# A change to a kernel

A Trainium2 kernel in Tile. Each change is traced through the code before it is run; then its result is given, and at the end why.

## The inputs

From the reference program:

~~~python
D_MODEL = 1024
BATCH = 1
SEQ = 256
DEPTH = 2
N_META = 16
CHUNK = 128
PAD = CHUNK
ROPE_THETA = 10000.0
EPS = 1e-6
LB_FLOOR = 1e-30
RET_HEADS = 4
RET_DK = 128
RET_DV = 256
HG_HEADS = 8
HG_DK = 128
HG_DV = 128
DA_HEADS = 8
DA_DH = 64
DA_DV = 2 * DA_DH
N_BRANCH = 3
BRANCH_WIDTH = 1024
D_FF = 2816
CONV_W = 3
Q_BLOCK = 128
MASK_VALUE = -1e30
RET_QK_W = RET_HEADS * RET_DK
RET_V_W = RET_HEADS * RET_DV
HG_K_W = HG_HEADS * HG_DK
HG_V_W = HG_HEADS * HG_DV
DA_QK_W = DA_HEADS * 2 * DA_DH
DA_V_W = DA_HEADS * DA_DV
IN_SPLITS = (RET_QK_W, RET_QK_W, RET_V_W, RET_V_W, HG_K_W, HG_K_W, HG_V_W, HG_V_W, DA_QK_W, DA_QK_W, DA_V_W, N_BRANCH * D_MODEL)
IN_WIDTH = sum(IN_SPLITS)
F32 = jnp.float32
kernel_name = 'hybrid_retention_hgrn2_diffattn_block'
_drawn_inputs = setup_inputs
def setup_inputs(seed: int = 0) -> dict:
    key = jax.random.key(seed)
    ks = jax.random.split(key, 16)
    def nrm(k, shape, scale):
        return jax.random.normal(k, shape, F32) * scale
    return {
        'x': nrm(ks[0], (BATCH, SEQ, D_MODEL), 1.0),
        'meta': nrm(ks[1], (N_META, D_MODEL), 1.0),
        'norm_mix_g': 1.0 + nrm(ks[2], (DEPTH, D_MODEL), 0.02),
        'w_in': nrm(ks[3], (DEPTH, D_MODEL, IN_WIDTH), D_MODEL ** -0.5),
        'w_branch': nrm(ks[4], (DEPTH, N_BRANCH, BRANCH_WIDTH, D_MODEL), BRANCH_WIDTH ** -0.5),
        'w_out': nrm(ks[5], (DEPTH, D_MODEL, D_MODEL), D_MODEL ** -0.5),
        'hg_lb': nrm(ks[6], (DEPTH, HG_K_W), 0.1),
        'da_lambda': nrm(ks[7], (DEPTH, 4, DA_DH), 0.1),
        'da_subln_g': 1.0 + nrm(ks[8], (DEPTH, DA_DV), 0.02),
        'norm_ffn_g': 1.0 + nrm(ks[9], (DEPTH, D_MODEL), 0.02),
        'w_ffn_in': nrm(ks[10], (DEPTH, D_MODEL, 2 * D_FF), D_MODEL ** -0.5),
        'ffn_conv_w': nrm(ks[11], (DEPTH, CONV_W, 2 * D_FF), CONV_W ** -0.5),
        'ffn_conv_b': nrm(ks[12], (DEPTH, 2 * D_FF), 0.01),
        'w_ffn_out': nrm(ks[13], (DEPTH, D_FF, D_MODEL), D_FF ** -0.5),
        'norm_final_g': 1.0 + nrm(ks[14], (D_MODEL,), 0.02),
    }
def setup_inputs(seed=0):
    import zlib
    import numpy as np
    out = dict(_drawn_inputs(seed))
    spreads = {}
    factors = {'da_subln_g': 4.753,
     'norm_ffn_g': 2.723,
     'ffn_conv_b': 5.683,
     'norm_final_g': 8.311,
     'hg_lb': 8.0}
    for name, (base, spread) in spreads.items():
        noise = np.random.default_rng([zlib.crc32(name.encode()), seed]).standard_normal(out[name].shape)
        drawn = base * np.exp(spread * noise) if base else spread * noise
        out[name] = __import__('jax').numpy.asarray(drawn.astype(out[name].dtype))
    for name, factor in factors.items():
        out[name] = (out[name] * factor).astype(out[name].dtype)
    return out
~~~

## The kernel

This version passes the check below. Parts that the changes do not touch are left out, as marked.

~~~python
import bisect
import heapq
import math
from contextlib import ExitStack
import numpy as np
import concourse.bass as bass
import concourse.tile as tile
from concourse import mybir
F32 = mybir.dt.float32
F32R = mybir.dt.float32r
U8 = mybir.dt.uint8
AF = mybir.ActivationFunctionType
ALU = mybir.AluOpType
PSUM = bass.MemoryType.PSUM
ADD, SUB, MUL = ALU.add, ALU.subtract, ALU.mult
P = 128
DEPTH = 2
META = 16
SEQ = 256
T = META + SEQ
D = 1024
KD = D // P
FF = 2816
FK = FF // P
EPS = 1e-6
THETA = 10000.0
RET_HEADS, RET_DK = 4, 128
DA_DH = 64
MASKED = -1e30
LEVELS = (64, 32, 16, 8, 4, 2, 1)
TAIL = T - 2 * P
BANK = 512
CHUNK_TILES = 8
SLOTS = 14
LEAD = 6.0
MARGIN = 12.0
EARLY = 12.0
DEFER = 4
WARM = 11
MARKS = "+!*"
LATE = 3
BASE = {"rq": 0, "rk": 4, "rv": 8, "rg": 16, "hq": 24, "hf": 32, "hi": 40, "hg": 48,
        "dq": 56, "dk": 64, "dv": 72, "m0": 80, "m1": 88, "m2": 96}
def _pairs(name, lo, hi):
    return [(name, j) for j in range(lo, hi)]
ORDER = (
# ... lines 47 to 64 left out
    + [("*b2", 0), ("!da", 0)]
    + _pairs("m2", 0, 4) + _pairs("b2", 0, 4) + _pairs("wo", 0, 4) + _pairs("fi", 0, 22)
    + _pairs("fo", 0, 4)
)
def _ktiles(name):
    return FK if name == "fo" else KD
def _turns(li):
    pairs = [x for x in ORDER if x[0][0] not in MARKS]
    if li == DEPTH - 1:
        pairs = [x for x in pairs if x[0] != "fo"]
# ... lines 75 to 88 left out
STREAM = sum(2 * _ktiles(n) for n, _ in ORDER if n[0] not in MARKS)
def _rope_perm(d):
    out = []
    for q in range(d // 32):
        out += list(range(16 * q, 16 * q + 16))
        out += list(range(d // 2 + 16 * q, d // 2 + 16 * q + 16))
    return np.array(out)
def _columns(name, tile_):
    c = np.arange(tile_ * P, (tile_ + 1) * P)
    if name in ("rq", "rk"):
        return c[_rope_perm(128)]
    if name in ("dq", "dk"):
        p = _rope_perm(64)
        return c[np.concatenate([p, 64 + p])]
    return c
def _stream(w_in, w_branch, w_out, w_ffn_in, w_ffn_out):
    out = np.empty((DEPTH, STREAM, P, P), np.float32)
    for li in range(DEPTH):
        tiles = sum(_turns(li), [])
        for i, (name, j, k, f) in enumerate(tiles):
# ... lines 109 to 112 left out
            elif name == "wo":
                w, cols = w_out[li], _columns(name, 2 * j + f)
            elif name == "fi":
                w, cols = w_ffn_in[li], _columns(name, j + f * FK)
            else:
# ... lines 118 to 122 left out
def _rope_tables(d, reps):
    f = np.float32
    inv = f(THETA) ** (-np.arange(0, d, 2, dtype=f) / f(d))
    ang = np.arange(T, dtype=f)[None, :] * inv[:, None].astype(f)
    cos, sin = np.cos(ang).astype(f), np.sin(ang).astype(f)
    perm = _rope_perm(d)
    c = np.concatenate([cos, cos])[perm]
    s = np.concatenate([-sin, sin])[perm]
    return np.tile(c, (reps, 1)), np.tile(s, (reps, 1))
C_COS_R, C_SIN_R, C_COS_D, C_SIN_D, C_MASK, C_IDENT, C_OWN, C_DECT, C_FIRST, C_SUM, C_MAP, C_END = \
    np.cumsum([0, T, T, T, T, T, P, P, P, 4 * META, 4 * META, 2]).tolist()
def _constants():
# ... lines 135 to 142 left out
    def decay(keys, queries):
        gap = (queries[None, :] - keys[:, None]).astype(f)
        d = np.exp(lg[None, :, None] * np.maximum(gap, 0)[:, None, :]) * f(RET_DK ** -0.5)
        return np.where(gap[:, None, :] >= 0, d, 0).astype(f)
# ... lines 147 to 149 left out
    for i in range(2 * RET_HEADS):
        rows = slice(i * TAIL, (i + 1) * TAIL)
        c[rows, C_DECT + i * TAIL : C_DECT + (i + 1) * TAIL] = inside[:, i % RET_HEADS]
    hd, m, q = k[:, None] // (2 * META), k[:, None] // META % 2, k[:, None] % META
    to, key = k[None, : 4 * META] // META, k[None, : 4 * META] % META
# ... lines 155 to 157 left out
    def level(s, keys, queries):
        q, key = np.arange(queries)[None, :], np.arange(keys)[:, None]
        return ((key // (2 * s) == q // s) & (key % (2 * s) < s)).astype(f)
    def odd(keys, queries):
        return (np.arange(keys)[:, None] == 2 * np.arange(queries)[None, :] + 1).astype(f)
    def even(keys, queries):
        return (np.arange(keys)[:, None] == np.arange(queries)[None, :] // 2 * 2).astype(f)
    lev = np.zeros((P, 2 * 64 + 192), f)
    block = [level(s, 32, 16) for s in LEVELS[2:6]] + [odd(32, 16), even(32, 32)]
    lev[:, :112] = np.tile(np.concatenate(block, axis=1), (4, 1))
# ... lines 168 to 170 left out
S_GM, S_GF, S_LB, S_SUB, S_CW, S_CB, S_LAM, S_END = np.cumsum(
    [0, DEPTH * KD, DEPTH * KD, DEPTH * 8, DEPTH, DEPTH * 3 * 2 * FK, DEPTH * 2 * FK,
     DEPTH * 4 * DA_DH]).tolist()
def _small(norm_mix_g, norm_ffn_g, hg_lb, da_subln_g, ffn_conv_w, ffn_conv_b,
           da_lambda):
    def feat(a):
        a = a.reshape(-1, a.shape[-1] // P, P)
        return a.transpose(2, 0, 1).reshape(P, -1)
    parts = [feat(norm_mix_g), feat(norm_ffn_g), feat(hg_lb), feat(da_subln_g),
             feat(ffn_conv_w), feat(ffn_conv_b),
             np.broadcast_to(da_lambda.reshape(1, -1), (P, da_lambda.size))]
    return np.ascontiguousarray(np.concatenate(parts, axis=1))
def _layout(x, meta, norm_mix_g, w_in, w_branch, w_out, hg_lb, da_lambda, da_subln_g,
            norm_ffn_g, w_ffn_in, ffn_conv_w, ffn_conv_b, w_ffn_out, norm_final_g):
    h = np.concatenate([meta, x[0]], axis=0).T.reshape(KD, P, T).transpose(1, 0, 2)
    c, dec, lev = _constants()
    return {
        "h": np.ascontiguousarray(h).reshape(P, KD * T),
        "w": _stream(w_in, w_branch, w_out, w_ffn_in, w_ffn_out),
        "small": _small(norm_mix_g, norm_ffn_g, hg_lb, da_subln_g, ffn_conv_w,
                        ffn_conv_b, da_lambda),
        "const": c, "dec": dec, "lev": lev,
        "gl": np.ascontiguousarray(np.broadcast_to(norm_final_g.reshape(1, D), (P, D))),
    }
class _Op:
    __slots__ = ("engine", "run", "cost", "key", "func", "tiles", "need", "after", "ready")
    def __init__(self, engine, run, cost, key, func):
        self.engine, self.run, self.cost, self.key, self.func = engine, run, cost, key, func
        self.tiles, self.need, self.after, self.ready = set(), 0, [], 0.0
class _Plan:
    CROSS = 0.4
    FREE = 0.5
    SWITCH = 1.3
    SETS = {AF.Exp: "le", AF.Ln: "le", AF.Silu: "silu", AF.Sigmoid: "sigmoid"}
    def __init__(self, tc):
        self.tc, self.nc = tc, tc.nc
        self.ops, self.seen, self.tag, self.room = [], {}, {}, {}
        self.key = 0.0
        self.group = None
        self.psum = set()
        self.main = []
    def tile(self, pool, shape, dtype, tag, bufs, name):
        t = pool.tile(shape, dtype, tag=tag, name=name, bufs=bufs)
        n = t.tensor.name
        self.seen[n] = []
        if tag in ("main", "bank", "acc"):
            self.psum.add(n)
        self.tag[n] = tag
        self.room[tag] = bufs
        return t
    def _span(self, ap):
        step = ap.ap[0][0]
        lo = ap.offset % step
        hi = lo + 1 + sum((n - 1) * abs(s) for s, n in ap.ap[1:])
        if ap.tensor.name in self.psum:
            lo, hi = lo // BANK * BANK, -(-hi // BANK) * BANK
        return ap.tensor.name, lo, hi
    def add(self, engine, run, cost, outs, ins, func=None):
        op = _Op(engine, run, cost, self.key, func)
        deps = set()
        for aps, write in ((ins, False), (outs, True)):
            for ap in aps:
                n, lo, hi = self._span(ap)
                if n not in self.seen:
                    continue
                op.tiles.add(n)
                keep = []
                for e in self.seen[n]:
                    if e[0] < hi and lo < e[1] and (write or e[3]):
                        deps.add(e[2])
                        if write and lo <= e[0] and e[1] <= hi:
                            continue
                    keep.append(e)
                keep.append((lo, hi, op, write))
                self.seen[n] = keep
        deps.discard(op)
        op.need = len(deps)
        for d in deps:
            d.after.append(op)
        self.ops.append(op)
        if self.group is not None:
            self.group.append(op)
        return op
    def hold(self, *tiles):
        for t in tiles:
            self.ops[-1].tiles.add(t.tensor.name)
    def queue(self, first, last):
        first.need += 1
        last.after.append(first)
    def in_turn(self, ops):
        taken, last = {}, {}
        for op in ops:
            for n in sorted(op.tiles):
                tag = self.tag[n]
                if n in taken:
                    self.queue(op, taken[n])
                    continue
                taken[n] = op
                if last.get(tag, op) is not op:
                    self.queue(op, last[tag])
                last[tag] = op
    def spread(self, ops, a, b):
        total = sum(o.cost + 0.25 for o in ops)
        at = 0.0
        for o in ops:
            o.key = a + (b - a) * at / total
            at += o.cost + 0.25
    def order(self):
        times, mains = [m.key for m in self.main], set(self.main)
        for op in self.ops:
            i = bisect.bisect_right(times, op.key - EARLY) - 1
            if i >= 0 and op not in mains:
                self.queue(op, self.main[i])
        left = {}
# ... lines 285 to 294 left out
        def push(op):
            nonlocal count
            count += 1
            heapq.heappush(later[op.engine], (op.ready, count, op))
# ... lines 299 to 301 left out
        def start(op, t):
            want = {}
            for n in op.tiles:
                if n not in held:
                    want[self.tag[n]] = want.get(self.tag[n], 0) + 1
            for tag, k in want.items():
                if len(free[tag]) < k:
                    return None
                t = max(t, sorted(free[tag])[k - 1])
            return t
        def rank(op):
            late = 8.0 if op.func in self.SETS and self.SETS[op.func] != tables else 0.0
            return op.key + late
        self.end = engines
        self.busy = {e: 0.0 for e in engines}
        todo = len(self.ops)
        while len(out) < todo:
            best = None
            for e, t0 in engines.items():
                while later[e] and later[e][0][0] <= t0:
                    _, c, op = heapq.heappop(later[e])
                    now[e].append((c, op))
                found = None
                for c, op in now[e]:
                    t = start(op, t0)
                    if t is not None and (found is None or (t, rank(op), c) < found[:3]):
                        found = (t, rank(op), c, op)
                if later[e]:
                    t1 = later[e][0][0]
                    if found is None or t1 < found[0]:
                        found = (t1, 0.0, -1, None)
                if found is not None and (best is None or found[0] < best[0]):
                    best = found + (e,)
            if best is None:
# ... lines 336 to 341 left out
            cost = op.cost
            if op.func in self.SETS and self.SETS[op.func] != tables:
                tables = self.SETS[op.func]
                cost += self.SWITCH
# ... lines 346 to 348 left out
            for n in op.tiles:
                if n not in held:
                    held.add(n)
                    f = free[self.tag[n]]
# ... lines 353 to 360 left out
            for o in op.after:
                o.need -= 1
                o.ready = max(o.ready, done + (self.CROSS if o.engine != e else 0.0))
                if o.need == 0:
                    push(o)
            if op.run is not None:
                out.append(op)
            else:
                todo -= 1
        return out
    def issue(self):
        order = [None] + self.order()
        with self.tc.manual_schedule():
            for op in order:
                if op is None:
                    self.nc.scalar.preload_act_table_set("natural_log_exp_and_others")
                else:
                    op.run()
class _Engine:
    def __init__(self, plan, engine, name, fixed, each):
        self.plan, self.engine, self.name, self.fixed, self.each = plan, engine, name, fixed, each
    def __getattr__(self, method):
        f = getattr(self.engine, method)
        def call(*args, **kw):
            aps = [(k, x) for k, x in list(enumerate(args)) + list(kw.items()) if isinstance(x, bass.AP)]
            outs = [x for k, x in aps if k in (0, "out", "accum_out")]
            ins = [x for k, x in aps if k not in (0, "out", "accum_out")]
            n = math.prod(outs[0].shape[1:])
            cost = self.fixed + self.each * n
            if self.name == "act":
                cost += 0.093 * (len(aps) - 2) - (0.043 if ins[0].tensor.name in self.plan.psum else 0.0)
            elif self.name == "pool" and method != "memset":
                cost += 1.6e-3 * n
            if method == "reciprocal":
# ... lines 395 to 397 left out
            elif method == "transpose":
                cost = 0.11
            elif method == "matmul" and args[1].dtype == F32R:
                cost = max(0.107, n / 2400 + 0.003)
            elif method == "matmul":
# ... lines 403 to 407 left out
class _Weights:
    def __init__(self, plan, pool, w, act, dve, sp):
        self.plan, self.pool, self.w = plan, pool, w
        self.act, self.dve, self.sp = act, dve, sp
        self.used = 0
    def next(self):
        c, i = divmod(self.used, CHUNK_TILES)
        self.used += 1
        if i == 0:
            due = self.plan.key
            shape = [P, CHUNK_TILES * P]
            raw = self.plan.tile(self.pool, shape, F32, "wraw", 3, f"wraw{c}")
            hi = self.plan.tile(self.pool, shape, F32R, "whi", 4, f"whi{c}")
            lo = self.plan.tile(self.pool, shape, F32R, "wlo", 4, f"wlo{c}")
            self.plan.key = due - LEAD
            pieces = 1 if c > 1 else 2
            for p in range(pieces):
                n = CHUNK_TILES * P // pieces
                cols = slice(p * n, (p + 1) * n)
                self.sp.dma_start(raw[:, cols], self.w[c][:, cols])
                self.act.activation(hi[:, cols], raw[:, cols], AF.Copy)
                self.dve.tensor_tensor(out=lo[:, cols], in0=raw[:, cols], in1=hi[:, cols].bitcast(F32), op=SUB)
            self.plan.key = due
            self.cut = hi, lo
        hi, lo = self.cut
        return hi[:, i * P : (i + 1) * P], lo[:, i * P : (i + 1) * P]
    def chunk(self):
        for _ in range(CHUNK_TILES):
            self.next()
        return self.cut
def build(tc, a, depth=DEPTH, probe=None):
    with ExitStack() as ctx:
        plan = _Plan(tc)
        _trace(ctx, tc, plan, a, depth, probe or {})
        plan.issue()
    return plan
def _trace(ctx, tc, plan, a, depth, probe):
    nc = tc.nc
    act = _Engine(plan, nc.scalar, "act", 0.094, 0.833e-3)
    dve = _Engine(plan, nc.vector, "dve", 0.068, 1.042e-3)
    pe = _Engine(plan, nc.tensor, "pe", 0.0, 4 / 2400)
    pool = _Engine(plan, nc.gpsimd, "pool", 0.04, 0.85e-3)
    sync = _Engine(plan, nc.sync, "sp", 0.06, 4 / 360e3)
    act_queue = _Engine(plan, nc.scalar, "act", 0.06, 0.0)
    cp = ctx.enter_context(tc.tile_pool(name="cp", bufs=1))
    wp = ctx.enter_context(tc.tile_pool(name="wp", bufs=3))
    sp = ctx.enter_context(tc.tile_pool(name="sp", bufs=SLOTS))
    gp = ctx.enter_context(tc.tile_pool(name="gp", bufs=3))
    tp = ctx.enter_context(tc.tile_pool(name="tp", bufs=2))
    mp = ctx.enter_context(tc.tile_pool(name="mp", bufs=2, space=PSUM))
    bp = ctx.enter_context(tc.tile_pool(name="bp", bufs=2, space=PSUM))
    weights = _Weights(plan, wp, a["w"], act, dve, sync)
    serial = [0]
    def new(pool_, shape, dt, tag, bufs, name):
        serial[0] += 1
        return plan.tile(pool_, shape, dt, tag, bufs, f"{name}_{serial[0]}")
    def fixed(shape, name, dt=F32):
        return new(cp, shape, dt, name, 1, name)
    def slot(name, dt=F32):
        return new(sp, [P, 4 * T], dt, "slot", SLOTS, name)
    def slot4(name, dt=F32):
        return slot(name, dt).rearrange("p (a t) -> p a t", a=4)
    def gate_tile(name):
        return new(gp, [P, KD, T], F32, "gate", 3, name)
    def temp(cols, tag, bufs=2):
        return new(tp, [P, cols], F32, tag, bufs, tag)
    def temp2(tag, bufs=2):
        return temp(2 * T, tag, bufs).rearrange("p (a t) -> p a t", a=2)
    def bank(name):
        return new(bp, [P, 512], F32, "bank", 2, name)
    def acc_bank(name):
        return new(bp, [P, 512], F32, "acc", 2, name)
    def tt(out, x, y, op):
        dve.tensor_tensor(out=out, in0=x, in1=y, op=op)
    def stt(out, x, s, y, op0, op1):
        dve.scalar_tensor_tensor(out=out, in0=x, scalar=s, in1=y, op0=op0, op1=op1)
    def ts(out, x, s1, s2, op0, op1=ALU.bypass):
        dve.tensor_scalar(out=out, in0=x, scalar1=s1, scalar2=s2, op0=op0, op1=op1)
    def pair(t, n=2):
        return t.unsqueeze(1).to_broadcast([t.shape[0], n, t.shape[1]])
    def note(name, t):
        if name in probe:
            sync.dma_start(probe[name], t)
    small = fixed([P, S_END], "small")
    fixed([P, KD], "pad")
    plan.key = -10.0
    sync.dma_start(small[:, :S_LB], a["small"][:, :S_LB])
    h = fixed([P, KD, T], "h")
    for k in range(0, KD, 2):
        plan.key = -9.0 if k == 0 else 1.4 * k - 7.0
        sync.dma_start(h[:, k : k + 2, :].rearrange("p a t -> p (a t)"), a["h"][:, k * T : (k + 2) * T])
    plan.key = 7.0 + EARLY
    sync.dma_start(small[:, S_LB:], a["small"][:, S_LB:])
    plan.key = 12.0 + EARLY
    const = fixed([P, C_END], "const")
    sync.dma_start(const, a["const"])
    ident = const[:, C_IDENT : C_IDENT + P]
    masks = fixed([P, 5 * 64], "masks", U8)
    lev = masks[:, : 2 * 64]
    inner = masks[:64, 2 * 64 :]
    lev_f = slot("levf")[:, : 5 * 64]
    sync.dma_start(lev_f, a["lev"])
    plan.key = 18.0 + EARLY
    dve.tensor_copy(masks, lev_f)
    plan.key = -5.0
    def ones(value, name):
        t = fixed([P, P], name)
        pool.memset(t, value)
        return t
    def ones_round(value, name):
        t = fixed([P, P], name, F32R)
        f = slot("ones")[:, :P]
        pool.memset(f, value)
        act.activation(t, f, AF.Copy)
        return t
    ones_d = ones(1.0 / D, "ones_d")
    plan.key = -9.5
    warm = bank("warm")
    for _ in range(WARM):
        pe.matmul(warm[:, :P], ones_d, ones_d, start=True, stop=True)
    plan.key = -5.0
    ones_r = ones_round(1.0 / 256, "ones_r")
    ones_h = ones_round(1.0 / 128, "ones_h")
    eps = fixed([P, 1], "eps")
    pool.memset(eps, EPS)
    xs = [[fixed([P, KD // 2, T], f"x{n}{i}", F32R) for n in "hl"] for i in range(3)]
    def x_tile(k, folded):
        return tuple(t[:, k % 4, :] for t in xs[1 if k >= 4 else 2 if folded else 0])
    rstd = fixed([P, T], "rstd")
    lbp, keep, floor = (fixed([P, DEPTH, 8], n) for n in ("lbp", "keep", "floor"))
    nlam, subg, fmap = (fixed([P, DEPTH], n) for n in ("nlam", "subg", "fmap"))
    def lambda_init(li):
        return 0.8 - 0.6 * math.exp(-0.3 * li)
    def parameters():
        raw = small[:, S_LB : S_LB + 16].rearrange("p (l k) -> p l k", l=DEPTH)
        mx, sm = temp(8, "p8"), temp(8, "p8")
        e = temp(16, "p16", 1).rearrange("p (l k) -> p l k", l=DEPTH)
        tt(mx, raw[:, 0], raw[:, 1], ALU.max)
        tt(e, raw, pair(mx), SUB)
        act.activation(e, e, AF.Exp)
        tt(sm, e[:, 0], e[:, 1], ADD)
        dve.reciprocal(sm, sm)
        tt(e, e, pair(sm), MUL)
        tt(lbp[:, 0], e[:, 0], e[:, 0], SUB)
        tt(lbp[:, 1], e[:, 0], e[:, 1], ADD)
        tt(lbp[:, 1], lbp[:, 1], e[:, 0], SUB)
        ts(keep, lbp, -1.0, 1.0, MUL, ADD)
        ts(floor, lbp, 1e-30, None, ALU.max)
        lp = small[:, S_LAM:S_END].rearrange("p (m two d) -> p m two d", two=2, d=DA_DH)
        pr = temp(2 * T, "two_c", 1)[:, : 2 * DEPTH * DA_DH].rearrange("p (m d) -> p m d", d=DA_DH)
        sl = temp(8, "p8")[:, : 2 * DEPTH]
        tt(pr, lp[:, :, 0, :], lp[:, :, 1, :], MUL)
        dve.tensor_reduce(out=sl, in_=pr, axis=mybir.AxisListType.X, op=ADD)
        act.activation(sl, sl, AF.Exp)
        for li in range(DEPTH):
            one = slice(li, li + 1)
            tt(nlam[:, one], sl[:, 2 * li + 1 : 2 * li + 2], sl[:, 2 * li : 2 * li + 1], SUB)
            ts(nlam[:, one], nlam[:, one], -lambda_init(li), None, ADD)
            ts(fmap[:, one], nlam[:, one], const[:, C_MAP + 1 : C_MAP + 2], const[:, C_MAP : C_MAP + 1], MUL, ADD)
            ts(subg[:, one], small[:, S_SUB + li : S_SUB + li + 1], 1.0 - lambda_init(li), None, MUL)
    def rsqrt(out, ms):
        lg = temp(T, "lnms")[:, : ms.shape[1]]
        act.activation(lg, ms, AF.Ln, bias=eps)
        act.activation(out, lg, AF.Exp, scale=-0.5)
    class Norm:
        def __init__(self, g, first=0, adds=dve):
            self.g, self.first, self.adds = g, first, adds
            self.acc = temp2("sum", 1)[:, :, first:]
            self.rest = None
            self.folded = False
            self.pairs = 0
        def take(self, ks):
            for k in ks:
                hi, lo = x_tile(k, False)
                act.activation(hi, h[:, k, :], AF.Identity, scale=self.g[:, k : k + 1])
                stt(lo, h[:, k, :], self.g[:, k : k + 1], hi.bitcast(F32), MUL, SUB)
        def square(self, ks):
            x = h[:, ks[0] : ks[-1] + 1, self.first :]
            if ks[0] == 0:
                act.activation(self.acc, x, AF.Square)
                return
            sq = temp2("two_c", 1)[:, : len(ks), self.first :]
            act.activation(sq, x, AF.Square)
            if ks[-1] == KD - 1 and len(ks) == 1:
                self.rest = sq[:, 0, :]
            else:
                acc = self.acc[:, : len(ks), :]
                self.adds.tensor_tensor(out=acc, in0=acc, in1=sq, op=ADD)
        def mean(self):
            tt(self.acc[:, 0, :], self.acc[:, 0, :], self.acc[:, 1, :], ADD)
            self.ps = bank("ms")[:, self.first : T]
            pe.matmul(self.ps, ones_d, self.acc[:, 0, :], start=True, stop=self.rest is None)
        def finish(self):
            if self.rest is None:
                self.mean()
            else:
                pe.matmul(self.ps, ones_d, self.rest, start=False, stop=True)
            rsqrt(rstd[:, self.first :], self.ps)
        def next(self):
            self.pairs += 1
            if self.pairs != DEFER + 1:
                return
            self.folded = True
            ys = []
            for k in range(KD):
                plan.key = clock[0] - 12.0 + 0.3 * k
                if k % 4 == 0:
                    ys.append(slot4("y"))
                y = ys[-1][:, k % 4, :]
                pool.tensor_tensor(out=y, in0=h[:, k, :], in1=rstd, op=MUL)
                plan.key = clock[0] - 6.0 + 0.7 * k
                hi, lo = x_tile(k, True)
                act.activation(hi, y, AF.Identity, scale=self.g[:, k : k + 1])
                stt(lo, y, self.g[:, k : k + 1], hi.bitcast(F32), MUL, SUB)
    def le_set():
        silus = [op for op in plan.ops if op.func == AF.Silu]
        op = plan.add("act", None, 0.0, [], [], AF.Ln)
        for before in silus:
            plan.queue(op, before)
    clock = [0.0]
    ahead = []
    rowed = True
    def products(xs, name, j, t0=0):
        if name in BASE or name == "fi":
            norm.next()
        if ahead:
            return ahead.pop()
        tiles = turns.pop(0)
        main = lambda: new(mp, [P, 2, 512], F32, "main", 2, "main")[:, :, t0:T]
        ps = {i: main() for i in sorted({x[1] for x in tiles})}
        to = {x: ps[x[0]][:, x[1], :] for x in {x[1::2] for x in tiles}}
        if (name, j) == ("fo", 3):
            to[j, 1] = main()[:, 1, :]
        cost = 3 * ((T - t0) / 2400 + 0.003)
        nk = _ktiles(name)
        if name == "fi" and rowed:
            for half in range(2):
                operands = {}
                for k in range(4 * half, 4 * half + 4):
                    for f in range(2):
                        plan.key = clock[0]
                        operands[k, f] = weights.next() + tuple(x[:, t0:] for x in xs(k))
                for turn in range(2):
                    plan.key = clock[0]
                    def run(half=half, turn=turn, operands=operands):
                        if turn:
                            nc.tensor.drain()
                        for k in range(4 * half, 4 * half + 4):
                            for q in range(3):
                                for m in range(2):
                                    rows = slice(64 * m, 64 * m + 64)
                                    f = (m + turn + half) % 2
                                    wh, wl, hi, lo = (x[rows] for x in operands[k, f])
                                    w, x = ((wh, hi), (wh, lo), (wl, hi))[q]
                                    nc.tensor.matmul(to[j, f], w, x, start=k == q == turn == 0, stop=k == KD - 1 and q == 2 and turn == 1)
                    reads = [x for key in operands for x in operands[key]]
                    plan.main.append(plan.add("pe", run, 4 * cost, [to[j, f] for f in range(2)], reads))
                    clock[0] += 4 * cost
            plan.key = clock[0] - 1.0
            return ps[j]
        for _, i, k, f in tiles:
            hi, lo = (x[:, t0:] for x in xs(k))
            plan.key = clock[0]
            wh, wl = weights.next()
            def run(o=to[i, f], wh=wh, wl=wl, hi=hi, lo=lo, first=k == 0, last=k == nk - 1):
                nc.tensor.matmul(o, wh, hi, start=first, stop=False)
                nc.tensor.matmul(o, wh, lo, start=False, stop=False)
                nc.tensor.matmul(o, wl, hi, start=False, stop=last)
            plan.main.append(plan.add("pe", run, cost, [to[i, f]], [wh, wl, hi, lo]))
            clock[0] += cost
        plan.key = clock[0] - 1.0
        if (name, j) == ("fo", 3):
            return [to[j, f] for f in range(2)]
        ahead.extend(ps[i] for i in ps if i != j)
        return ps[j]
    def evacuate(out, ps):
        factor = pair(rstd[:, T - ps.shape[2] :])
        if norm.folded:
            act.activation(out, ps, AF.Copy)
        elif norm.adds is pool and norm.pairs == 1:
            act.activation(out, ps, AF.Copy)
            plan.key += 2.0
            pool.tensor_tensor(out=out, in0=out, in1=factor, op=MUL)
        else:
            tt(out, ps, factor, MUL)
    def rotate(out, ps, table):
        t0 = T - ps.shape[2]
        sh = temp2("two_c", 1)[:, :, t0:]
        dve.stream_shuffle(sh, ps, mask=[(i + 16) % 32 for i in range(32)])
        tt(out, ps, pair(const[:, 2 * table * T + t0 : (2 * table + 1) * T]), MUL)
        tt(sh, sh, pair(const[:, (2 * table + 1) * T + t0 : (2 * table + 2) * T]), MUL)
        tt(out, out, sh, ADD)
    def split(hi, lo, x):
        act.activation(hi, x, AF.Copy)
        tt(lo, x, hi.bitcast(F32), SUB)
    def to_tokens(src, vt, e):
        pt = bank("vt").rearrange("p (f c e) -> p f c e", f=2, c=2)
        for f in range(2):
            for c in range(2):
                pe.transpose(pt[:, f, c, :], src[:, f, c * P : (c + 1) * P], ident)
        for f in range(2):
            act.activation(vt[:, :, e + f * P : e + (f + 1) * P], pt[:, f], AF.Copy)
    def tail_tokens(tails):
        pm = bank("vm")
        pe.transpose(pm[:, :P], tails, ident)
        vs = temp(P, "vs", 4)
        act.activation(vs, pm[:, :P], AF.Copy)
        return vs
    def mean(ones_, sq):
        n = sq.shape[1]
        hi = new(tp, [P, T], F32R, "hsh", 2, "hsh")[:, :n]
        lo = new(tp, [P, T], F32R, "hsl", 1, "hsl")[:, :n]
        act.activation(hi, sq, AF.Copy)
        dve.tensor_tensor(out=lo, in0=sq, in1=hi.bitcast(F32), op=SUB)
        ms = bank("ms")[:, :n]
        pe.matmul(ms, ones_, hi, start=True, stop=False)
        pe.matmul(ms, ones_, lo, start=False, stop=True)
        return ms
    def split_blocks(name, blocks, t0):
        his, los = [], []
        for x in blocks:
            hi, lo = slot4(name + "hi", F32R), slot4(name + "lo", F32R)
            split(hi[:, :, t0:], lo[:, :, t0:], x[:, :, t0:])
            his.append(hi)
            los.append(lo)
        return lambda k: (his[k // 4][:, k % 4, :], los[k // 4][:, k % 4, :])
    for li in range(depth):
        last = li == depth - 1
        turns = _turns(li)
        t0 = META - 2 if last else 0
        if li == 0:
            norm = Norm(small[:, S_GM : S_GM + KD], adds=pool)
            for k in range(KD):
                plan.key = 1.4 * k - 4.0
                norm.take([k])
            for j in range(4):
                plan.key = 1.0 + 2.5 * j
                norm.square([2 * j, 2 * j + 1])
            norm.finish()
            plan.key = 13.0 + EARLY
            parameters()
        st = {}
        def ret_tail():
            q, k = (st[n][:, :, 2 * P :].unsqueeze(1).to_broadcast([P, 2, 4, TAIL]) for n in ("rq", "rk"))
            ks = temp(P, "tw")
            twice = lambda t: t.rearrange("p (e h t) -> p e h t", e=2, h=4)
            pool.tensor_copy(twice(ks), k)
            s1 = bank("s1")[:, :P]
            pe.matmul(twice(s1), ks, q, start=True, stop=True)
            w = temp(P, "tw")
            tt(w, s1, const[:, C_DECT : C_DECT + P], MUL)
            o = acc_bank("ro")[:, :P]
            pe.matmul(o, st["rvs"], w, start=True, stop=True)
            st["ro"] = temp(P, "tw")
            act.activation(st["ro"], o, AF.Copy)
        def ret_head(hd):
            q, k, vt, gate = st["rq"], st["rk"], st["rvt"], st["rg"]
            if hd == 0:
                st["dec"] = slot4("dec")
                sync.dma_start(st["dec"].rearrange("p h t -> p (h t)"), a["dec"])
            dec = st["dec"][:, hd, :]
            s1 = bank("s1")
            a1 = temp(T + P + TAIL, "wts")
            parts = ((0, t0, t0, dec[:, t0:]), (P, P, T, dec[:, : P + TAIL]))
            for k0, q0, at, _ in parts:
                pe.matmul(s1[:, at : at + T - q0], k[:, hd, k0 : k0 + P], q[:, hd, q0:], start=True, stop=True)
                plan.hold(a1)
            for _, q0, at, by in parts:
                tt(a1[:, at : at + T - q0], s1[:, at : at + T - q0], by, MUL)
            os = [acc_bank("ro") for _ in range(2)]
            sq = temp2("sum", 1)
            for e in range(2):
                o = os[e]
                ec = slice((hd * 2 + e) % 4 * P, (hd * 2 + e) % 4 * P + P)
                v = vt[(hd * 2 + e) // 4]
                pe.matmul(o[:, t0:T], v[:, 0, ec], a1[:, t0:T], start=True, stop=False)
                pe.matmul(o[:, P:T], v[:, 1, ec], a1[:, T : T + P + TAIL], start=False, stop=True)
            for e in range(2):
                i = (e * 4 + hd) * TAIL
                tt(os[e][:, 2 * P : T], os[e][:, 2 * P : T], st["ro"][:, i : i + TAIL], ADD)
            for e in range(2):
                act.activation(sq[:, e, t0:], os[e][:, t0:T], AF.Square)
            tt(sq[:, 0, t0:], sq[:, 0, t0:], sq[:, 1, t0:], ADD)
            r = temp(T, "hr")
            rsqrt(r[:, t0:], mean(ones_r, sq[:, 0, t0:]))
            for e in range(2):
                g = gate[:, hd * 2 + e, t0:]
                y = temp(T, "ho")[:, t0:]
                tt(y, os[e][:, t0:T], r[:, t0:], MUL)
                tt(g, y, g, MUL)
        def hg_heads(b):
            hs = range(4)
            col = lambda t, hd: t[:, li, 4 * b + hd : 4 * b + hd + 1]
            k, q = st[f"hf{b}"], st[f"hq{b}"]
            total = st[f"he{b}"]
            for hd in hs:
                ts(total[:, hd, :], total[:, hd, :], col(keep, hd), col(floor, hd), MUL, ADD)
                ts(k[:, hd, :], k[:, hd, :], col(keep, hd), None, MUL)
            at = slot4("at")
            tail = slice(2 * P, T)
            kt = temp(4 * 4 * TAIL, "kt", 1).rearrange("p (l h t) -> p l h t", l=4, h=4)
            qt = temp(12 * TAIL, "qt", 1)
# ... lines 810 to 817 left out
            def halves(t, s, end=2 * P):
                return t[:, :, :end].rearrange("p h (n two s) -> p h n two s", two=2, s=s)
            def right(t, s):
                return halves(t, s, t.shape[2])[:, :, :, 1, :]
            def fill(out, mask, x):
                s = out.shape[3]
                mask = mask.rearrange("p (n s) -> p n s", s=s).unsqueeze(1).to_broadcast([P, 8, 16 // s, s])
                dve.copy_predicated(out, mask, x.rearrange("p g (n s) -> p g n s", s=s))
            def blocks(calls, out, *moving):
                def run():
                    for o, keys, x in calls:
                        nc.tensor.matmul(o, keys, x, start=True, stop=True)
                plan.add("pe", run, 0.02 * len(calls) + 0.3, [out], [k, *moving])
            def quarters(out, moving, x):
                return blocks([(out[32 * t : 32 * t + 32, 2 * hd + c], k[:, hd, c * P + 32 * t : c * P + 32 * t + 32], x(hd, c, t))
                               for hd in hs for c in range(2) for t in range(4)], out, moving)
# ... lines 834 to 839 left out
            for i, s in reversed(list(enumerate(LEVELS))):
                pl = bank("lev")
                wide = pl[:, :256].rearrange("p (g t) -> p g t", g=8)
                some = pl[:, :128].rearrange("p (g t) -> p g t", g=8)
                tokens = lambda c, t: slice(c * P + 32 * t, c * P + 32 * t + 32)
                if s == 1:
                    quarters(wide, q, lambda hd, c, t: q[:, hd, tokens(c, t)])
# ... lines 847 to 857 left out
                elif s == 32:
                    for t in range(4):
                        here = slice(32 * t, 32 * t + 32)
                        act.activation(at[here, :, : 2 * P].rearrange("p h (c t) -> p h c t", c=2)[:, :, :, here],
                                       near[here].rearrange("p (h c) t -> p h c t", c=2), AF.Copy)
# ... lines 863 to 873 left out
                else:
# ... lines 875 to 878 left out
                    for hd in hs:
                        keys = lambda t: k[:, hd, t : t + 32]
                        lanes = [slice(t, t + 32) for t in range(0, P, 32)]
                        calls += [(far[lanes[t], hd, :64], keys(t // 2 * P + t % 2 * 32), q[:, hd, t // 2 * P + 64 : t // 2 * P + P]) for t in range(4)]
                        calls += [(far[lanes[t], hd, 64:], keys(P + 32 * t), last_q[:, hd, :] if t < 2 else q[:, hd, tail]) for t in range(4)]
# ... lines 884 to 909 left out
            pm = acc_bank("pm")
            for i, cols in enumerate((slice(0, 128), slice(128, 192))):
                pe.matmul(pm[:, cols], kt[:, 2 * i : 2 * i + 2].rearrange("p l h t -> p (l h t)"), qt[:, cols], start=True, stop=True)
            dve.copy_predicated(am[:64], inner[:, :64], pm[:64, :64])
            low = pm[64:, 64:128].rearrange("p (h t) -> p h t", h=4)
# ... lines 915 to 922 left out
            for g in range(2):
                px = bank("px")[:, : 2 * (P + TAIL)].rearrange("p (h t) -> p h t", h=2)
                for j in range(2):
                    pe.matmul(px[:, j, :], k[:, 2 * g + j, :P], q[:, 2 * g + j, P:], start=True, stop=True)
                act.activation(ax[:, 2 * g : 2 * g + 2, :], px, AF.Copy)
            return lambda: hg_outputs(b, am, at, ax)
        def hg_outputs(b, am, at, ax):
            vt = st[f"hvt{b}"]
            pt = bank("ht")[:, : 4 * TAIL]
            pe.matmul(pt, st[f"hvs{b}"], am, start=True, stop=True)
            inside = temp(4 * TAIL, "am", 3)
            act.activation(inside, pt, AF.Copy)
            for hd in range(4):
                g = st["hg"][:, 4 * b + hd, t0:]
                o = acc_bank("ho")
                ec = slice(hd * P, hd * P + P)
                pe.matmul(o[:, t0:P], vt[:, 0, ec], at[:, hd, t0:P], start=True, stop=False)
                pe.matmul(o[:, P:T], vt[:, 0, ec], ax[:, hd, :], start=False, stop=False)
                pe.matmul(o[:, P:T], vt[:, 1, ec], at[:, hd, P:], start=False, stop=True)
                tt(o[:, 2 * P : T], o[:, 2 * P : T], inside[:, hd * TAIL : (hd + 1) * TAIL], ADD)
                sq = temp(T, "hsq")
# ... lines 944 to 949 left out
        def da_first(b):
# ... lines 951 to 956 left out
            for m in range(2):
                half = slice(64 * m, 64 * m + 64)
                act.activation(qs.rearrange("p (h m q) -> p h m q", h=4, m=2)[half, :, m, :], q[half, :, :META], AF.Copy)
            pool.memset(w, 0.0)
            s = bank("ds")
            pe.matmul(s[:, : 4 * META].rearrange("p (h k) -> p h k", h=4), qs, k[:, :, :META], start=True, stop=True)
            dve.tensor_tensor_reduce(out=p, in0=s[:, : 4 * META], in1=const[:, C_FIRST:C_SUM], scale=1.0,
                                     scalar=-3e38, op0=ADD, op1=ALU.max, accum_out=nm)
# ... lines 965 to 970 left out
            wt = bank("wt")
            pe.matmul(wt[:, : 4 * META], w, const[:, C_SUM:C_MAP], start=True, stop=True)
            st[f"dw{b}"] = temp(4 * META, "am", 3)
            act.activation(st[f"dw{b}"], wt[:, : 4 * META], AF.Copy)
            st[f"dt{b}"], st[f"do{b}"] = (temp(P, n, 1).rearrange("p (g h t) -> p g h t", g=2, h=4) for n in ("dt", "dot"))
        def da_head(b, hd):
# ... lines 977 to 985 left out
            def scores():
                for q0, nk, at in tiles:
                    for m in range(2):
                        half = slice(64 * m, 64 * m + 64)
                        nc.tensor.matmul(ss[m][:, at : at + nk], q[half, hd, q0 : q0 + P], k[half, hd, :nk], start=True, stop=True)
            plan.add("pe", scores, 0.95, [x[:, : T + P + META] for x in ss], [q[:, hd, :], k[:, hd, :]])
            plan.hold(*sb, a1)
            for i, (q0, nk, at) in enumerate(tiles):
                mask = const[:, C_MASK + T - nk : C_MASK + T]
                for m in range(2):
                    cols = slice(at, at + nk)
                    dve.tensor_tensor_reduce(out=sb[m][:, cols], in0=ss[m][:, cols], in1=mask, scale=1.0,
                                             scalar=-3e38, op0=ADD, op1=ALU.max, accum_out=nm[:, i, m : m + 1])
# ... lines 999 to 1018 left out
            o = acc_bank("do")
            ec = slice(hd * P, hd * P + P)
            pe.matmul(o[:, t0:T], vt[:, 0, ec], a1[:, t0:T], start=True, stop=False)
            pe.matmul(o[:, P + META : T], vt[:, 1, ec], a1[:, T : T + P], start=False, stop=True)
            for g, c in ((0, 2 * P), (1, P)):
                act.activation(st[f"do{b}"][:, g, hd, :], o[:, c : c + TAIL], AF.Copy)
            sub_norm(out[:, hd, t0 : 2 * P], o[:, t0 : 2 * P])
        def sub_norm(out, o):
            n = o.shape[1]
            sq = temp(T, "hsq")[:, :n]
            act.activation(sq, o, AF.Square)
            r = temp(T, "hr")[:, :n]
            rsqrt(r, mean(ones_h, sq))
            stt(out, o, subg[:, li : li + 1], r, MUL, MUL)
        def da_tail(b):
# ... lines 1034 to 1039 left out
            x = acc_bank("do")[:, :P]
            pe.matmul(x, st[f"dvs{b}"], w, start=True, stop=True)
            tt(o, o, x, ADD)
            y = temp(P, "tw")
# ... lines 1044 to 1047 left out
        def behind(f, until, apart=1):
            plan.group = ops = []
            rest = f()
            plan.group = None
            plan.in_turn(ops)
            mine = chains.setdefault(until[:2], [])
            mine.append(ops)
            if len(mine) > apart:
                plan.queue(ops[0], mine[-1 - apart][-1])
            jobs.append((until, clock[0], ops))
            return rest
        def settle(name):
            mine = [x for x in jobs if x[0] == name]
            jobs[:] = [x for x in jobs if x[0] != name]
            n = len(mine)
            for i, (_, begin, ops) in enumerate(mine):
                begin = max(begin, mine[0][1])
                span = clock[0] - MARGIN - begin
                step = span / (n + 1)
                plan.spread(ops, begin + i * step, begin + (i + 2) * step if n > 1 else begin + span)
        def block(name):
            if name not in st:
                st[name] = slot4(name)
            return st[name]
        def values(ps, vt, e):
            src = temp2("vsrc")
            evacuate(src, ps)
            plan.key += 2.0
            to_tokens(src, vt, e)
            return src
        def final():
# ... lines 1079 to 1081 left out
            accs = [[acc_bank("fo") for _ in range(2)], [bank("fo") for _ in range(2)]]
            plan.key = clock[0] - 6.0
            gain = gate_tile("gain").rearrange("p k t -> p (k t)")[:, :D]
            sync.dma_start(gain, a["gl"])
            y = gate_tile("y").rearrange("p k t -> p (k t)")[:, : 2 * D].rearrange("p (t d) -> p t d", t=2)
            sq = gate_tile("sq").rearrange("p k t -> p (k t)")[:, : 2 * D].rearrange("p (t d) -> p t d", t=2)
            tokens = lambda t: slice(META + t * P, META + (t + 1) * P)
            plan.key = clock[0] - 1.0
            for t in range(2):
                for k in range(KD):
                    pe.matmul(accs[t][k // 4][:, k % 4 * P : (k % 4 + 1) * P], h[:, k, tokens(t)], ident, is_transpose=True, start=k % 4 == 0, stop=False)
            cost = 3 * (BANK / 2400 + 0.012)
            groups = [(t, c) for t in range(2) for c in range(2)]
# ... lines 1095 to 1098 left out
            for k, t, c in order:
                plan.key = clock[0]
                if k not in chunks:
                    chunks[k] = weights.chunk()
                cols = slice(c * BANK, (c + 1) * BANK)
                wh, wl = (x[:, cols] for x in chunks[k])
                gh, gl = (x[k // 4][:, k % 4, tokens(t)] for x in (hi, lo))
                o = accs[t][c]
                def run(o=o, wh=wh, wl=wl, gh=gh, gl=gl, end=k == FK - 1):
                    nc.tensor.matmul(o, gh, wh, start=False, stop=False)
                    nc.tensor.matmul(o, gl, wh, start=False, stop=False)
                    nc.tensor.matmul(o, gh, wl, start=False, stop=end)
                plan.main.append(plan.add("pe", run, cost, [o], [wh, wl, gh, gl]))
                clock[0] += cost
                if k < FK - 1:
                    continue
                plan.key = clock[0]
                ms = [red[:, 4 * t + i : 4 * t + i + 1] for i in range(4)]
                act.activation(sq[:, t, cols], o, AF.Square, accum_out=ms[c])
# ... lines 1118 to 1125 left out
                for c, queue in ((1, sync), (0, act_queue)):
                    cols = slice(c * BANK, (c + 1) * BANK)
                    queue.dma_start(a["out"][:, t * D + c * BANK : t * D + (c + 1) * BANK], y[:, t, cols])
        for name, j in ORDER:
# ... lines 1130 to 1147 left out
            elif name[0] == "*":
                plan.key = clock[0] - MARGIN
                n = name[1:]
                if n == "b2":
# ... lines 1152 to 1156 left out
            if name[0] in MARKS:
                continue
            two = slice(2 * (j % 2), 2 * (j % 2) + 2)
            both = slice(2 * j, 2 * j + 2)
            if name in BASE:
                lo = 0 if name in ("rk", "rv", "hf", "hi", "dk", "dv") else t0
# ... lines 1163 to 1179 left out
                elif name in ("dq", "dk"):
                    t = block(f"{name}{j // 2}")
                    rotate(t[:, two, lo:], ps, 1)
                    if lo and j % 2:
                        pool.memset(t[:, :, :lo], 0.0)
                elif name == "rv":
# ... lines 1186 to 1208 left out
                else:
                    t = block(f"{name}{j // 2}")
                    evacuate(t[:, two, lo:], ps)
                    if name == "hf" and j % 2:
                        st[f"he{j // 2}"] = slot4("he")
                        act.activation(st[f"he{j // 2}"], t, AF.Sigmoid)
                        act.activation(t, t, AF.Sigmoid, scale=-1.0)
                    if lo and j % 2:
                        pool.memset(t[:, :, :lo], 0.0)
            elif name in ("b0", "b1", "b2"):
# ... lines 1219 to 1231 left out
            elif name == "wo":
# ... lines 1233 to 1239 left out
                if j == 3:
                    norm.finish()
            elif name == "fi":
                ps = products(lambda k: x_tile(k, norm.folded), name, j, t0)
                if j % 4 == 0:
                    st.setdefault("ghi", []).append(slot4("ghi", F32R))
                    st.setdefault("glo", []).append(slot4("glo", F32R))
                u = ps
                if not norm.folded:
                    u = temp2("two_a")[:, :, t0:]
                    evacuate(u, ps)
# ... lines 1251 to 1267 left out
            else:
                hi, lo = st["ghi"], st["glo"]
                ps = products(lambda k: (hi[k // 4][:, k % 4, :], lo[k // 4][:, k % 4, :]), name, j)
                if j == 0:
                    norm = Norm(small[:, S_GM + (li + 1) * KD : S_GM + (li + 2) * KD])
                    le_set()
                for ks, x in ([([6], ps[0].unsqueeze(1)), ([7], ps[1].unsqueeze(1))] if j == 3 else [([2 * j, 2 * j + 1], ps)]):
                    if ks[0] == 6:
                        plan.key -= 22 * 0.35
                    if ks[0] == 7:
                        norm.rest = True
                        norm.mean()
                        plan.key = clock[0] - 1.0
                    hk = h[:, ks[0] : ks[-1] + 1, :]
                    tt(hk, hk, x, ADD)
                    norm.square(ks)
                    norm.take(ks)
        if not last:
            norm.finish()
def kernel(**inputs):
# ... lines 1288 to 1292 left out
    for name, v in arrays.items():
        feed[f"in_{name}"] = v
        args[name] = nc.dram_tensor(f"in_{name}", v.shape, mybir.dt.from_np(v.dtype), kind="ExternalInput").ap()
    args["out"] = nc.dram_tensor("out", (P, 2 * D), F32, kind="ExternalOutput").ap()
# ... lines 1297 to 1302 left out
~~~

## The check

Each version is built for the chip and then run in the instruction-level simulator with its race detector on. The run must end, and the outputs must be finite and agree with the reference within bounds. A version can fail by a data race, a semaphore race, a deadlock, NaN or inf, wrong values, a read of memory that it has not written, or a refusal by the build. The simulator fills memory that was never written with NaN and refuses most reads of bytes that still belong to an earlier tile. Tile gives a tile its slot at its first write; tiles of one tag take their slots in the order in which the code first writes them, while other ready work may be reordered; a deadlock over slots is found when the kernel is built.

## Change 1, to the kernel above

~~~diff
--- before.py
+++ after.py
@@ -651,7 +651,7 @@
                     plan.key = clock[0]
                     def run(half=half, turn=turn, operands=operands):
                         if turn:
-                            nc.tensor.drain()
+                            pass
                         for k in range(4 * half, 4 * half + 4):
                             for q in range(3):
                                 for m in range(2):
~~~

### Trace

1. One hunk, inside `run` of the row-tiled branch of `products` (`name == "fi" and rowed`). `nc.tensor.drain()` under `if turn:` becomes `pass`. It touches the TensorE queue between turn 0 and turn 1 of each half, and so the two PSUM banks of one "main" tile. No shape, pool tag, semaphore or flag changes.

2. Is the branch live? `rowed = True` is printed and no printed line resets it. ORDER contains `_pairs("fi", 0, 22)`, so each of the two layers reaches it. Some "fi" products might be handed over by `ahead.pop()`, but `return ps[j]` in this branch leaves before `ahead.extend`. `_turns` is partly left out; `to` is indexed by `to[j, f]` with f 0 and 1. The branch runs.

3. The banks: `main` is `[P, 2, 512]` F32, 4096 bytes per partition, so two 2 KiB banks. `ps[x[0]][:, x[1], :]` puts f = 0 in the first bank and f = 1 in the second. Columns used are T - t0 = 272 in layer 0 and 272 - 14 = 258 in the last layer; each output stays in one bank and covers all 128 output partitions, four quadrants.

4. The row tiles: `rows = slice(64 * m, 64 * m + 64)` is applied to weights and moving operand. So m = 0 uses array rows 0 to 63 and m = 1 rows 64 to 127: two different row tiles. The target is `f = (m + turn + half) % 2`.
   - half 0, turn 0: m0 writes bank 0, m1 writes bank 1.
   - half 0, turn 1: m0 writes bank 1, m1 writes bank 0.
   - half 1, turn 0: m0 writes bank 1, m1 writes bank 0.
   - half 1, turn 1: m0 writes bank 0, m1 writes bank 1.
   Each turn issues 4 * 3 * 2 = 24 matmuls, m alternating.

5. Within a turn, do the two row tiles ever meet in a bank? For fixed turn and half, m0 and m1 always have opposite f. That is safe while they run side by side.

6. At half 0 to half 1 no drain stood before either. Turn 1 of half 0 and turn 0 of half 1 have the same mapping (m0 to 1, m1 to 0), so each bank stays with its row tile. The `+ half` term closes this boundary.

7. At turn 0 to turn 1, half 0: the last matmul of turn 0 is k = 3, q = 2, m = 1, into bank 1 from rows 64 to 127. The first of turn 1 is k = 0, q = 0, m = 0, f = (0 + 1 + 0) % 2 = 1, into bank 1 from rows 0 to 63. These are neighbours in issue order if nothing is scheduled between, in different row tiles, in the same bank and quadrants. Half 1 repeats it: m1 last into bank 0, then m0 into bank 0.

8. Does anything else order them? `_Plan.add` gives turn 1 a dependency on turn 0 since both write the same outputs, but that only fixes issue order on the one PE queue. The printed code places no other wait there. The Trainium skill's PSUM page states that different row tiles cannot access one bank at the same time and that software must synchronise them; it reports error 1004 at four or more columns, and here there are 258 or 272.

9. Does in-order completion of matmuls rescue it? The Trainium skill's TensorE page says matmuls start and end in program order, yet on different row groups they overlap, starting about 4 ns apart. A 272-column matmul streams for about 113 ns warm, so ordered ends still leave simultaneous writes into the bank. Queue order is not enough here, and Tile's own tracking gives two TensorE instructions queue order only.

10. Could other PE work always fall between the turns? `order` is partly left out, but turn 1 becomes ready when turn 0 is done and mains sit at adjacent keys 4 * cost apart. With 22 pairs per layer and two boundaries each, 88 chances, some pair is likely adjacent.

11. Values: `start=k == q == turn == 0` is true only at k = 0, q = 0, turn 0, once per bank, and `stop` sits in half 1, turn 1. Every bank still gets all k and both row halves; the arithmetic is untouched, so no wrong value follows unless the collision itself corrupts.

12. Slots and operands are unchanged, so no deadlock, refusal or unwritten read arises. The removed drain was the only ordering between row tiles exchanging banks. The forecast is a PSUM bank conflict at the first "fi" turn change, reported as a race; the remaining doubt is whether the detector follows row tiles.

Verdict before the run: it fails with a data race (chance of passing: 8 in 100).

### Result

The version failed with a data race.

~~~text
PsumBankConflict: PSUM bank conflict (core 0): PE WRITE(main_510_993) and the earlier PE WRITE(main_510_993) both use PSUM bank 1, partitions 0-31, and nothing orders them: the earlier instruction is PE instruction #3957 and engine PE is only synchronized with PE instructions through #3885. PSUM collision: two Tensor Engine matmuls from different row tiles (stationary operands at SBUF partitions 64 and 0, tiling mode 64x128) write the same PSUM bank quadrant (partitions 0-127 and 0-127) without ordering. The PE array runs different row tiles of one tiling mode concurrently; on trn2 this is NRT error 1004 (PSUM_COLLISION) at 4 or more fp32 columns per matmul and silently wrong sums at 1-2 columns.
Prior Instruction I-7630 :  PE Matmult out=[dt.float32@main_510_993_set+512:[[1024, 128], [1, 272]]] in=[dt.float32r@xh0_14_89_set+70448:[[1088, 64], [1, 272]], dt.float32r@wlo136_996_set+66432:[[1024, 64], [1, 128]]] start_tensor_calc=False stop_tensor_calc=False tile_size=(64, 128) tile_position=(64, 0) 
Current Instruction I-7634 :  PE Matmult out=[dt.float32@main_510_993_set+512:[[1024, 128], [1, 272]]] in=[dt.float32r@xh0_14_89_set:[[1088, 64], [1, 272]], dt.float32r@whi136_995_set+128:[[1024, 64], [1, 128]]] start_tensor_calc=False stop_tensor_calc=False tile_size=(64, 128) tile_position=(0, 0) 
~~~

## Trying a fix

Steps 7 to 9 found this fault: #3957 is turn 1's first write, from row tile 0 (I-7634), meeting I-7630's from row tile 64 in bank 1 of main_510_993, with PE synchronized only through #3885. This repair stops the row tiles exchanging banks; the drain stays out.

~~~diff
--- before.py
+++ after.py
@@ -651,14 +651,9 @@
                     plan.key = clock[0]
                     def run(half=half, turn=turn, operands=operands):
-                        if turn:
-                            pass
                         for k in range(4 * half, 4 * half + 4):
+                            wh, wl, hi, lo = operands[k, turn]
                             for q in range(3):
-                                for m in range(2):
-                                    rows = slice(64 * m, 64 * m + 64)
-                                    f = (m + turn + half) % 2
-                                    wh, wl, hi, lo = (x[rows] for x in operands[k, f])
-                                    w, x = ((wh, hi), (wh, lo), (wl, hi))[q]
-                                    nc.tensor.matmul(to[j, f], w, x, start=k == q == turn == 0, stop=k == KD - 1 and q == 2 and turn == 1)
+                                w, x = ((wh, hi), (wh, lo), (wl, hi))[q]
+                                nc.tensor.matmul(to[j, turn], w, x, start=k == q == 0, stop=k == KD - 1 and q == 2)
                     reads = [x for key in operands for x in operands[key]]
                     plan.main.append(plan.add("pe", run, 4 * cost, [to[j, f] for f in range(2)], reads))
~~~

Each turn now issues 12 matmuls over all 128 rows into its own bank, to[j, turn], so no two row tiles share a bank and no drain is needed. Over the two halves each bank receives eight k and three products, with one start and one stop. The operations still declare both banks and all operands, which only over-orders the plan. A changed order of fp32 sums and the switch beside the row-tiled scores are the small remaining risks. Chance of passing: 93 in 100.

The patched version passed the check.

The run confirms that the full-row matmuls pass without the drain; the patched version was not run on a chip. The try's "#3957 is turn 1's first write" is false: the message gives #3957 to the earlier instruction, turn 0's last write. The patch cures the fault, since no row tiles are left to exchange banks here. It gives up the row tiling of this branch, and with it the side-by-side work of the two 64-row tiles.

## Why change 1 failed

The deciding rule stands in the Trainium skill's PSUM page and in the message: different row tiles may not write one bank and quadrant concurrently, and software must order them. Before the change, `nc.tensor.drain()` under `if turn:` protected these lines, because a drain waits until the engine is idle. A chip would be harmed: the page measured error 1004 at four or more columns, and these writes are far wider.

The trace in hindsight. The forecast was right. Step 7 decided it: it predicted k = 3, q = 2, m = 1 against k = 0, q = 0, m = 0 in bank 1, which is the printed pair. Steps 3, 4 and 9 hold as recounted. Step 10 rested partly on the left-out `order` and called adjacency only likely; the message settles that nothing ordered this pair. Step 2 leaned on the partly unseen `_turns`; the message shows that the branch is live. Step 12's doubt whether the detector follows row tiles is settled: it does. The patched version passed, so no fault outside the replaced matmuls was hidden behind this one; it no longer holds row tiles in this branch, so it does not test step 6.

To carry over. When a drain between row-tiled matmuls is removed, compute which bank and quadrants each row tile writes before and after that point; if a different row tile then writes the same bank and quadrant and nothing else orders the two, TensorE queue order does not protect them.
